# A change to a kernel

A Trainium2 kernel in raw Bass. Each change is traced through the code before it is run; then its result is given, and at the end why.

## The inputs

From the reference program:

~~~python
D_MODEL = 1024
BATCH = 1
SEQ = 256
DEPTH = 2
DEC_BATCH = 1
DEC_SEQ = 1024
PAST_LEN = 256
GRID_W = 64
N_HEADS = 16
HEAD_DIM = D_MODEL // N_HEADS
WIN_H = 8
WIN_W = 16
Q_BW = WIN_W
KEY_BW = 2 * WIN_W
CTX_QBLOCK = 128
D_FF = ((8 * D_MODEL // 3 + 255) // 256) * 256
N_BANDS = 16
PE_DIM = 1 + 2 * N_BANDS
FILT_W = 64
MOD_SHIFT = 0.05
DECAY_MIN = math.log(1e2) / 1.5
DECAY_MAX = math.log(1e2) / 0.3
N_HY = (DEPTH + 1) // 2
N_NA = DEPTH // 2
ALPHA = (2 * DEPTH) ** 0.25
BETA = (8 * DEPTH) ** -0.25
LN_EPS = 1e-5
kernel_name = "hyena_natten_deepnorm_dit_step"
_drawn_inputs = setup_inputs
def setup_inputs(seed: int = 0) -> dict:
    key = jax.random.key(seed)
    ks = iter(jax.random.split(key, 40))
    f32 = jnp.float32
    def nrm(shape, scale):
        return jax.random.normal(next(ks), shape, f32) * scale
    D = D_MODEL
    return {
        "x_prompt": nrm((BATCH, SEQ, D), 1.0),
        "x_sample": nrm((DEC_BATCH, DEC_SEQ, D), 1.0),
        "cache_k": nrm((DEC_BATCH, N_NA, N_HEADS, PAST_LEN, HEAD_DIM), 1.0),
        "cache_v": nrm((DEC_BATCH, N_NA, N_HEADS, PAST_LEN, HEAD_DIM), 1.0),
        "c": nrm((DEC_BATCH, D), 1.0),
        "c_ctx": nrm((D,), 1.0),
        "ada_w": nrm((DEPTH, D, 6 * D), 0.5 * D ** -0.5),
        "ada_b": nrm((DEPTH, 6 * D), 0.02),
        "ln1_g": 1.0 + nrm((DEPTH, D), 0.02),
        "ln1_b": nrm((DEPTH, D), 0.02),
        "ln2_g": 1.0 + nrm((DEPTH, D), 0.02),
        "ln2_b": nrm((DEPTH, D), 0.02),
        "ffn_w_in": nrm((DEPTH, D, 2 * D_FF), D ** -0.5),
        "ffn_w_out": nrm((DEPTH, D_FF, D), BETA * D_FF ** -0.5),
        "hy_w_in": nrm((N_HY, D, 3 * D), D ** -0.5),
        "hy_sconv_w": nrm((N_HY, 3, 3 * D), 3 ** -0.5),
        "hy_sconv_b": nrm((N_HY, 3 * D), 0.02),
        "hy_pe_w1": nrm((N_HY, PE_DIM, FILT_W), PE_DIM ** -0.5),
        "hy_pe_b1": nrm((N_HY, FILT_W), 0.02),
        "hy_pe_w2": nrm((N_HY, FILT_W, FILT_W), FILT_W ** -0.5),
        "hy_pe_b2": nrm((N_HY, FILT_W), 0.02),
        "hy_pe_w3": nrm((N_HY, FILT_W, 2 * D), FILT_W ** -0.5),
        "hy_sin_freq": 1.0 + nrm((N_HY, 2, FILT_W), 0.1),
        "hy_decay": jax.random.uniform(next(ks), (N_HY, 2 * D), f32, DECAY_MIN, DECAY_MAX),
        "hy_bias": nrm((N_HY, D), 1.0),
        "hy_w_out": nrm((N_HY, D, D), BETA * D ** -0.5),
        "na_w_qkv": nrm((N_NA, D, 3 * D), D ** -0.5),
        "na_rpb": nrm((N_NA, N_HEADS, 2 * WIN_H - 1, 2 * WIN_W - 1), 0.1),
        "na_w_out": nrm((N_NA, D, D), BETA * D ** -0.5),
    }
def setup_inputs(seed=0):
    import zlib
    import numpy as np
    out = dict(_drawn_inputs(seed))
    spreads = {}
    factors = {'cache_k': 8.0, 'cache_v': 7.547, 'na_rpb': 64.0}
    for name, (base, spread) in spreads.items():
        noise = np.random.default_rng([zlib.crc32(name.encode()), seed]).standard_normal(out[name].shape)
        drawn = base * np.exp(spread * noise) if base else spread * noise
        out[name] = __import__('jax').numpy.asarray(drawn.astype(out[name].dtype))
    for name, factor in factors.items():
        out[name] = (out[name] * factor).astype(out[name].dtype)
    return out
~~~

## The kernel

This version passes the check below. Parts that the changes do not touch are left out, as marked.

~~~python
import concourse.bass as bass
from concourse import mybir
from collections import namedtuple
from contextlib import ExitStack
import math
import numpy as np
F32 = mybir.dt.float32
F32R = mybir.dt.float32r
BF16 = mybir.dt.bfloat16
ALU = mybir.AluOpType
ACT = mybir.ActivationFunctionType
AX = mybir.AxisListType
# ... lines 13 to 20 left out
NH, HD = 16, 64
# ... lines 22 to 35 left out
def hyena_natten_step(nc, t):
    ctx = ExitStack()
    with ctx:
        names = [0]
        def sb(name, shape, dt=F32, where=ctx):
            names[0] += 1
            return where.enter_context(nc.sbuf_tensor(f"{name}_{names[0]}", shape, dt))
        def sem(name, where=ctx):
            names[0] += 1
            if where is ctx:
                return ctx.enter_context(nc.semaphore(f"{name}_{names[0]}"))
            handle = nc.alloc_semaphore(f"{name}_{names[0]}")
            stage_sems.append(handle)
            return handle
# ... lines 50 to 88 left out
        w_loaded = [sem("w_loaded0"), sem("w_loaded1")]
        w_hi, w_split, w_used = sem("w_hi"), sem("w_split"), sem("w_used")
        def at(c, i=None, n=0):
            return c if i is None or n == 0 else i * n + c
        def load_entry(sp, c, src, i=None, n=0, width=1024):
# ... lines 94 to 96 left out
        def split_hi(act, c, i=None, n=0, width=1024):
# ... lines 98 to 101 left out
            act.activation(wh[:, s, 0:width], raw[:, s, 0:width], ACT.Copy).then_inc(w_hi, 1)
# ... lines 103 to 119 left out
        def modulation(dve, done, layer, sc, sh, ln):
            m0 = layer * 48
            scale, shift = mod[:, m0 + sc * 8:m0 + sc * 8 + 8, :], mod[:, m0 + sh * 8:m0 + sh * 8 + 8, :]
            dve.tensor_scalar(aff[:, 0, :, :], scale, 1.0, None, ALU.add).then_inc(done, 1)
# ... lines 124 to 126 left out
            else:
                g = ln_p[:, ln, :].unsqueeze(2).to_broadcast([128, 8, 2])
                b = ln_p[:, ln + 1, :].unsqueeze(2).to_broadcast([128, 8, 2])
                dve.tensor_tensor(aff[:, 1, :, :], aff[:, 0, :, :], b, ALU.mult).then_inc(done, 1)
                dve.wait_ge(done, 2)
                dve.tensor_tensor(aff[:, 1, :, :], aff[:, 1, :, :], shift, ALU.add).then_inc(done, 1)
                dve.tensor_tensor(aff[:, 0, :, :], aff[:, 0, :, :], g, ALU.mult).then_inc(done, 1)
                dve.tensor_scalar(axs[:, :, :], ln_p[:, ln:ln + 2, :], ALPHA, None, ALU.mult).then_inc(done, 1)
# ... lines 135 to 137 left out
        with stage() as st:
# ... lines 139 to 160 left out
            negt = place("negt", REST + 16384, [128, 10])
            cvec = place("cvec", REST + 16448, [128, 8, 2])
            w1 = place("pe_w1", REST + 16512, [PE_DIM, FILT])
            w2 = place("pe_w2", REST + 16768, [FILT, FILT])
            fcol = place("fcol", REST + 17024, [FILT, 4])
            za = place("za", REST, [128, TOK])
            zb = place("zb", REST + 5120, [128, TOK])
            cb = place("silu_c", REST + 10240, [128, 2, 1024])
# ... lines 169 to 175 stand in the diff
            m_in, c_in, hdb_ok, mlp_mm, arg_ok, dve_s, hd_ok = [
                sem(n, st) for n in ("m_in", "c_in", "hdb_ok", "mlp_mm", "arg_ok", "dve_s", "hd_ok")]
            f_w = [sem(f"f_w{b}", st) for b in range(2)]
            g_out = [sem(f"g_out{b}", st) for b in range(4)]
            ag_in = [sem(f"ag_in{b}", st) for b in range(8)]
            x_in = [sem(f"x_in{k}", st) for k in range(KT)]
            dec_ok, pe_k, win_ok, ker_ok, pq_ok, ph_ok, pl_ok, dft, odd_ok, spec_ev, pe_c, mod_ok = [
                sem(n, st) for n in ("dec_ok", "pe_k", "win_ok", "ker_ok", "pq_ok", "ph_ok", "pl_ok", "dft", "odd_ok", "spec_ev",
                                 "pe_c", "mod_ok")]
            coef, xh_ok, xm_ok, xl_p, xl_v = [sem(n, st) for n in ("coef", "xh_ok", "xm_ok", "xl_p", "xl_v")]
# ... lines 186 to 194 stand in the diff
            def gbank(g):
                return pg[1][:, g % 2 * 512:g % 2 * 512 + 512]
            def basis_part(j, hl):
                return bas[j // 5][:, j % 5, hl, :]
            def made_in(s):
                q, j = s // 10, s % 10
                if q == 3 or j > 7:
                    return ()
# ... lines 203 to 211 left out
            def _(sp):
# ... lines 213 to 249 left out
                    sp.wait_ge(spec_ev, 1 + s + 1)
                    a = j // 2
                    for side, tile in enumerate((a, 4 + (a ^ 1)) if j < 8 else (8, 9)):
                        sp.dma_start(spec[tile, :, j % 2, 256 * q:256 * q + 256], gout[:, s % 4, side, :]).then_inc(g_out[s % 4], 16)
                    if s == 20:
                        load_entry(sp, ei, wsrc(ei))
                        load_entry(sp, ei + 1, wsrc(ei + 1))
                for b in range(4):
                    sp.wait_ge(g_out[b], 320)
# ... lines 259 to 265 stand in the diff
                load_ada(0)
                load_ada(1)
                for i in range(4):
                    for cc in range(2):
                        for role in range(3):
# ... lines 271 to 277 stand in the diff
                                sp.wait_ge(s_ok, i * 2 + (cc + 1))
# ... lines 279 to 286 stand in the diff
            def _(pool):
                pool.memset(meanw[:, :], 1.0 / D)
                pool.memset(eps[:, :], EPS)
                def basis_lo(j):
                    w = basis_width(j)
                    pool.wait_ge(w_hi, j + 1)
                    pool.tensor_tensor(basis_part(j, 1)[:, 0:w], raw[:, j % 2, 0:w], basis_part(j, 0)[:, 0:w].bitcast(F32),
                                       ALU.subtract).then_inc(w_split, 1)
                def pq_low(g):
# ... lines 296 to 307 left out
                        if g % 10:
                            pq_low(g - 1)
                        if g % 10 == 9:
                            pq_low(g)
                def x_low(k):
                    pool.wait_ge(xm_ok, k + 1)
                    pool.tensor_tensor(xk(k, 1), xr[k // 4][:, k % 4, 1, :], xk(k, 0).bitcast(F32),
                                       ALU.subtract).then_inc(xl_p, 1)
                split_lo(pool, ei)
# ... lines 317 to 325 stand in the diff
                    w = basis_width(j)
                    act.wait_ge(w_loaded[j % 2], 16 * (j // 2) + 16)
                    if j == 1:
                        act.wait_ge(pe_c, 16)
                    act.activation(basis_part(j, 0)[:, 0:w], raw[:, j % 2, 0:w], ACT.Copy).then_inc(w_hi, 1)
                def decay(q):
                    act.wait_ge(f_w[q % 2], 32 * (q // 2) + 32)
                    act.activation(dec[:, q % 2, :, :], dec[:, q % 2, :, :], ACT.Abs).then_inc(dec_ok, 1)
                    act.wait_ge(dec_ok, q + 1)
                def window(g):
                    if g >= 2:
                        act.wait_ge(pq_ok, g - 1)
                    act.activation(win[:, g % 2, :, :], dec[:, g // 10 % 2, :, :], ACT.Exp,
                                   scale=negt[:, g % 10:g % 10 + 1]).then_inc(win_ok, 1)
                def pq_high(g):
# ... lines 341 to 345 left out
                    act.activation(pq_h[g // 10 % 2][:, g % 10, :, :], pq[:, g % 2, :, :], ACT.Copy).then_inc(ph_ok, 1)
                def odd_half(s):
# ... lines 348 to 350 left out
                    act.activation(odd[:, s % 2, :], bank(s)[:, 256:512], ACT.Copy).then_inc(odd_ok, 1)
                def x_high(k):
# ... lines 353 to 357 left out
                    for p, (p0, p1) in enumerate(PARTS):
                        ins = act.activation(xk(k, 0)[:, p0:p1], xr[k // 4][:, k % 4, 1, p0:p1], ACT.Identity,
                                             scale=aff[:, 0, k, p:p + 1], bias=aff[:, 1, k, p:p + 1])
# ... lines 361 to 369 left out
                act.activation(hdb[:, 0, :], hd2[:, 0:128], ACT.Copy).then_inc(hd_ok, 1)
                act.activation(hdb[:, 1, :], hd2[:, LS:LS + 128], ACT.Copy).then_inc(hd_ok, 1)
# ... lines 372 to 392 left out
                        split_hi(act, ei + j)
                    odd_half(s)
                    if q == 3:
                        for k in X_AFTER.get(j, ()):
                            x_high(k)
                def high(i, cc, r):
                    b0, b1, src = TR[r]
                    act.wait_ge(tr, 1 + i * 6 + (3 * cc + r + 1))
# ... lines 401 to 406 stand in the diff
                    for cc in range(2):
# ... lines 408 to 415 stand in the diff
                                dst = za
                            elif role == 1:
                                act.wait_ge(x0_out, 1 + i * 32 + 16 * cc)
                                dst = zb
                            else:
                                act.wait_ge(s_out, i * 32 + (16 * cc + 16))
                                act.wait_ge(fold, i * 2 + (cc + 1))
                                dst = zb
# ... lines 424 to 430 stand in the diff
                dve.wait_ge(m_in, 64)
                for layer, (b, q) in enumerate(((0, 2), (1, 3))):
                    dve.wait_ge(mlp_mm, layer + 1)
                    dve.tensor_scalar(arg[:, :], ps_mlp[0:FILT, 0:TOK], fcol[:, b:b + 1],
                                      fcol[:, q:q + 1], ALU.add, ALU.mult).then_inc(dve_s, 1)
                    dve.wait_ge(dve_s, 5 * layer + 1)
                    dve.tensor_scalar(cyc[:, :], arg[:, :], 1.0 / (2 * math.pi), MAGIC, ALU.mult,
                                      ALU.add).then_inc(dve_s, 1)
# ... lines 439 to 441 left out
                    dve.scalar_tensor_tensor(arg[:, :], cyc[:, :], -TWO_PI_HI, arg[:, :], ALU.mult,
                                             ALU.add).then_inc(dve_s, 1)
                    dve.wait_ge(dve_s, 5 * layer + 4)
                    dve.scalar_tensor_tensor(arg[:, :], cyc[:, :], -TWO_PI_LO, arg[:, :], ALU.mult,
                                             ALU.add).then_inc(dve_s, 1)
# ... lines 447 to 452 left out
                dve.sem_inc(conv, 1)
                dve.sem_inc(tl_ok, 1)
                def generate(g):
# ... lines 456 to 458 left out
                    dve.scalar_tensor_tensor(ker, ker, 0.05, gbank(g), ALU.add, ALU.mult).then_inc(ker_ok, 1)
# ... lines 460 to 462 left out
                    dve.tensor_tensor(pq[:, g % 2, 0, :], win[:, g % 2, 0, :], win[:, g % 2, 1, :], ALU.add)
                    dve.tensor_tensor(pq[:, g % 2, 1, :], win[:, g % 2, 0, :], win[:, g % 2, 1, :],
                                      ALU.subtract).then_inc(pq_ok, 1)
                def combine(s):
# ... lines 467 to 471 left out
                    dve.tensor_tensor(gout[:, s % 4, 0, :], even, odd[:, s % 2, :], ALU.add)
                    if j % 2 == 0:
                        ins = dve.tensor_tensor(gout[:, s % 4, 1, :], even, odd[:, s % 2, :], ALU.subtract)
                    else:
                        ins = dve.scalar_tensor_tensor(gout[:, s % 4, 1, :], even, -1.0, odd[:, s % 2, :], ALU.mult, ALU.add)
                    ins.then_inc(spec_ev, 1)
                def x_low(k):
                    dve.wait_ge(xh_ok, k + 1)
                    r = xr[k // 4][:, k % 4, 1, :]
                    for p, (p0, p1) in enumerate(PARTS):
                        ins = dve.tensor_scalar(r[:, p0:p1], r[:, p0:p1], aff[:, 0, k, p:p + 1], aff[:, 1, k, p:p + 1],
                                                ALU.mult, ALU.add)
# ... lines 484 to 489 left out
                for s in range(40):
# ... lines 491 to 493 left out
                    if s == 20:
                        dve.wait_ge(pe_c, 16)
                        dve.tensor_tensor(mod[:, 0:16, :], pa[:, 0:32].rearrange("p (a b) -> p a b", b=2),
                                          adab[:, 0:16].unsqueeze(2).to_broadcast([128, 16, 2]), ALU.add).then_inc(mod_ok, 1)
                        dve.wait_ge(mod_ok, 1)
                        modulation(dve, coef, 0, SC1, SH1, None)
                    combine(s)
                    if q == 3:
                        for k in X_AFTER.get(j, ()):
                            x_low(k)
                def low(i, cc, r):
                    b0, b1, src = TR[r]
                    dve.wait_ge(th_ok, i * 6 + (3 * cc + r + 1))
# ... lines 507 to 529 stand in the diff
                            for n, (p0, p1) in enumerate(PARTS):
                                ins = dve.scalar_tensor_tensor(z[:, p0 + 1:p1], src[:, p0:p1 - 1], w[:, 0, 0:1],
                                                               z[:, p0 + 1:p1], ALU.mult, ALU.add)
                            ins.then_inc(cst, 1)
                            dve.wait_ge(cst, i * 6 + (j + 1))
                            for n, (p0, p1) in enumerate(PARTS):
                                ins = dve.scalar_tensor_tensor(z[:, p0:p1 - 1], src[:, p0 + 1:p1], w[:, 0, 2:3],
                                                               z[:, p0:p1 - 1], ALU.mult, ALU.add)
                            ins.then_inc(conv, 1)
                            if role == 1:
                                dve.wait_ge(conv, 1 + i * 6 + (j + 1))
                                dve.tensor_tensor(zb[:, :], zb[:, :], za[:, :], ALU.mult).then_inc(s_ok, 1)
                                dve.wait_ge(s_ok, i * 2 + (cc + 1))
                                for p0, p1 in PARTS:
                                    h = (p1 - p0) // 2
                                    back = zb[:, p1 - 1:p0 + h - 1:-1]
# ... lines 546 to 558 stand in the diff
                                              adab[:, 16:40].unsqueeze(2).to_broadcast([128, 24, 2]), ALU.add)
            @block.tensor
            def _(pe):
                def early_tile(m):
                    if m == 0:
                        pe.wait_ge(hd_ok, 1)
                    w = adw[m // 8][:, m % 8, :]
                    pe.wait_ge(ag_in[m // 2], 16)
                    for k in range(8):
                        last = pe.matmul(pa[:, 2 * m:2 * m + 2], w[:, k * 128:k * 128 + 128], silc[:, k, :],
# ... lines 569 to 624 left out
                def transposes(r):
                    b0, b1, dst = TR[r]
                    for b in range(b0, b1):
                        last = pe.transpose(dst[:, (b - b0) * 128:(b - b0) * 128 + 128], za[:, b * 128:b * 128 + 128],
                                            ident[:, :])
                    last.then_inc(tr, 1)
                for i in range(4):
                    for cc in range(2):
# ... lines 633 to 655 stand in the diff
        w0 = e0
        with stage() as st:
            base = (nc.sbuf_base + 31) // 32 * 32
            sb("arena_c", [128, 25600], F32, st)
            def place(name, at_byte, shape, dt=F32):
                return nc.alloc_sbuf_tensor_at(f"{name}_c", shape, dt, offset=base + at_byte).ap()
            ib_h = place("ib_hi", 0, [128, 18, 512], F32R)
            ib_l = place("ib_lo", 36864, [128, 18, 512], F32R)
# ... lines 664 to 672 left out
            g_in, y_out = [sem("g_in0", st), sem("g_in1", st)], [sem("y_out0", st), sem("y_out1", st)]
            pr_ok, y_ok = sem("pr_ok", st), sem("y_ok", st)
            b_in, bh_ok, bl_ok, sx_in, an_ok, yp_ok, ya, yb2, g_ok, ah_ok, al_ok = [
                sem(n, st) for n in ("b_in", "bh_ok", "bl_ok", "sx_in", "an_ok", "yp_ok", "ya", "yb", "g_ok", "ah_ok", "al_ok")]
            sx_in = [sx_in, sem("sx_in1", st)]
# ... lines 678 to 724 left out
            def _(pool):
                for f in range(10):
                    for hf in range(2):
                        pool.wait_ge(pr_ok, 2 * f + hf + 1)
                        pool.tensor_tensor(yb[:, hf, 0, :], yb[:, hf, 0, :], pr[:, 0, :], ALU.add)
# ... lines 730 to 741 left out
            def _(act):
                for f in range(10):
# ... lines 744 to 747 left out
                    if f < 5:
                        act.wait_ge(b_in, 16 * f + 16)
                        act.activation(piece(ib_h, f), raw_piece(f), ACT.Copy).then_inc(bh_ok, 1)
# ... lines 751 to 755 left out
                for c in range(8):
                    for j in range(3):
# ... lines 758 to 760 left out
                        if j == 1:
# ... lines 762 to 765 left out
                            act.activation(an[:, :], pi[c % 2][:, 512:1024], ACT.Copy).then_inc(an_ok, 1)
                        if j == 2:
                            act.activation(yt[:, LS:TOK], pi[c % 2][:, 1024:1280], ACT.Copy).then_inc(yp_ok, 1)
                    act.wait_ge(g_ok, c + 1)
                    act.activation(a_h[:, c, :], yt[:, :], ACT.Copy).then_inc(ah_ok, 1)
            @block.vector
            def _(dve):
                for f in range(10):
                    dve.wait_ge(w_used, ef0 + min(f, 8) + 1)
                    for hf in range(2):
# ... lines 776 to 782 left out
                        dve.tensor_tensor(yb[:, hf, 0, :], p, gsl[:, hf, 0, :], ALU.mult)
                        dve.tensor_tensor(pr[:, 0, :], m, gsl[:, hf, 1, :], ALU.mult)
                        dve.tensor_tensor(yb[:, hf, 1, :], m, gsl[:, hf, 0, :], ALU.mult)
                        dve.tensor_tensor(pr[:, 1, :], p, gsl[:, hf, 1, :], ALU.mult).then_inc(pr_ok, 1)
# ... lines 787 to 795 left out
                for c in range(8):
# ... lines 797 to 800 left out
                    dve.tensor_tensor(yt[:, 0:512], sym, an[:, :], ALU.add)
# ... lines 802 to 805 left out
                    dve.scalar_tensor_tensor(yt[:, :], sx[:, c % 2, 0:TOK], hb_p[:, c:c + 1],
                                             yt[:, :], ALU.mult, ALU.add).then_inc(yb2, 1)
                    dve.wait_ge(yb2, c + 1)
                    dve.tensor_tensor(yt[:, :], yt[:, :], sx[:, c % 2, TOK:2 * TOK], ALU.mult).then_inc(g_ok, 1)
# ... lines 810 to 813 left out
            def _(pe):
# ... lines 815 to 833 left out
                for c in range(8):
                    out = pi[c % 2]
                    for j in range(3):
# ... lines 837 to 839 left out
                        elif j == 0:
# ... lines 841 to 854 left out
        NORM = namedtuple("NORM", "units ends prod acc sq s2_ok s1_ok stat cst sd rc dg bc xc xn hi xm_ok lo")
        ORDER = (2, 0, 1)
        def stage_rest(layer, e0):
# ... lines 858 to 860 left out
            with stage() as st:
# ... lines 862 to 868 left out
                cb = place("silu_c", 40960, [128, 2, 1024])
# ... lines 870 to 881 left out
                acc_a = sb("ada_acc", [128, 10, 2], F32, st)
                pg = [st.enter_context(nc.psum_tensor(f"ps_r{layer}{g}", [128, 1536], F32)) for g in range(2)]
                px = st.enter_context(nc.psum_tensor(f"ps_x{layer}", [128, 1024], F32))
                x_in = [sem(f"x_in{k}", st) for k in range(KT)]
                xs_ok, coef1, coef2, xa_ok, y_out = [sem(n, st) for n in ("xs_ok", "coef1", "coef2", "xa_ok", "y_out")]
                silu, gated, hh_ok, hl_ok, out_mm, out_ok = [
                    sem(n, st) for n in ("silu", "gated", "hh_ok", "hl_ok", "out_mm", "out_ok")]
                cb_in, cb_ok, aw_in, ad_ok, aw_in2, ad_ok2, md_ok, md_r = [
                    sem(n, st) for n in ("cb_in", "cb_ok", "aw_in", "ad_ok", "aw_in2", "ad_ok2", "md_ok", "md_r")]
                aw_in = [aw_in, sem("aw_in1", st)]
# ... lines 892 to 895 left out
                n1, n2 = [NORM(u, e, *[sem(f"n{v}_{f}", st) for f in NORM._fields[2:]])
# ... lines 897 to 915 left out
                def _(sp):
# ... lines 917 to 919 left out
                    def load_ada(n):
                        if n >= 2:
                            sp.wait_ge(ad_ok, 2 * n - 2)
                        sp.dma_start((aw, aw2)[n % 2][:, :], t["ada_t"][24 + n, :, :]).then_inc(aw_in[n % 2], 16)
# ... lines 924 to 928 left out
                    if layer == 0:
                        sp.dma_start(cb0[:, :, :], t["crow"]).then_inc(cb_in, 16)
                        load_ada(0)
                        load_ada(1)
                    for m in range(7):
                        load_entry(sp, e0 + 3 + m, wsrc(e0 + 3 + m - wsh))
                        if layer == 0 and 1 <= m <= 3:
                            load_ada(2 * m)
                            load_ada(2 * m + 1)
# ... lines 938 to 940 left out
                    def step_in(i, e, r):
                        for j in range(4):
                            load_entry(sp, e + 2 + j, wsrc(at(e + 2 + j - wsh, r, 12)), r, 12)
                            if layer == 0 and r is None and j == 1:
                                sp.wait_ge(n1.stat, 3)
                                sp.dma_start(cb[:, :, :], t["crow"]).then_inc(cb_in, 16)
                                sp.wait_ge(ad_ok, 16)
                                sp.dma_start(aw[:, :], t["ada_t"][32, :, :]).then_inc(aw_in2, 16)
                            elif layer == 0 and r is not None:
# ... lines 950 to 952 left out
                                elif j < 3:
# ... lines 954 to 975 left out
                def _(pe):
                    def stat(ln, ci):
                        c0, c1 = CHUNKS[ORDER[ci]]
                        tiles = width(ci) // 128
# ... lines 980 to 984 left out
                        for v, s in enumerate((s1, s2)):
                            for n in range(tiles):
                                o = 512 + 2 * (v * tiles + n)
# ... lines 988 to 995 left out
                    def out_unit(m, ci):
# ... lines 997 to 1009 left out
                        last.then_inc(w_used if ci == 2 else n1.prod, 1)
# ... lines 1011 to 1057 left out
                    def last_unit(m, ci):
# ... lines 1059 to 1069 left out
                        last.then_inc(w_used if ci == 2 and m % 4 == 3 else n2.prod, 1)
# ... lines 1071 to 1083 left out
                def _(act):
# ... lines 1085 to 1097 left out
                    def modulate(ln, ci, ks):
                        c0, c1 = CHUNKS[ORDER[ci]]
                        p = int(c0 >= LS)
                        for k in ks:
                            q = 8 * ci + k
                            act.wait_ge(ln.xn, q + 1)
                            act.activation(a_h[:, k, c0:c1], xt[:, k, c0:c1], ACT.Identity,
                                           scale=aff[:, 0, k, p:p + 1], bias=aff[:, 1, k, p:p + 1]).then_inc(ln.hi, 1)
                            if q >= 2:
                                act.wait_ge(ln.lo, q - 1)
                            act.activation(xm[:, q % 2, 0:c1 - c0], xt[:, k, c0:c1], ACT.Identity,
                                           scale=aff[:, 0, k, p:p + 1], bias=aff[:, 1, k, p:p + 1]).then_inc(ln.xm_ok, 1)
                    def final(ci, ks):
                        c0, c1 = CHUNKS[ORDER[ci]]
                        for k in ks:
                            act.wait_ge(n2.xn, 8 * ci + k + 1)
                            act.activation(xt[:, k, c0:c1], xt[:, k, c0:c1], ACT.Identity, scale=ln_p[:, 4 * layer + 2, k:k + 1],
                                           bias=ln_p[:, 4 * layer + 3, k:k + 1]).then_inc(xa_ok, 1)
                    for k in range(KT):
                        act.wait_ge(x_in[k], 16)
                        if layer == 0:
                            act.activation(xt[:, k, :], xt[:, k, :], ACT.Copy, scale=ALPHA).then_inc(xs_ok, 1)
                        else:
                            act.activation(xt[:, k, :], xt[:, k, :], ACT.Identity, scale=axs[:, 0, k:k + 1],
# ... lines 1122 to 1124 left out
                    if layer == 0:
                        act.wait_ge(cb_in, 16)
                        act.activation(cb0[:, :, :], cb0[:, :, :], ACT.Silu).then_inc(cb_ok, 1)
# ... lines 1128 to 1149 left out
                    def step_in(i, e, r):
                        for k in range(2):
# ... lines 1152 to 1157 left out
                            act.activation(hh[:, i % 2, k, :], sg[:, :], ACT.Copy).then_inc(hh_ok, 1)
                            split_hi(act, e + 3 + 2 * k, r, 12)
                            if r is None:
                                for n in range(4 * k, 4 * k + 4):
                                    act.activation(xt[:, n, :], xt[:, n, :], ACT.Identity, scale=axs[:, 0, n:n + 1],
                                                   bias=axs[:, 1, n:n + 1]).then_inc(xa_ok, 1)
                                if layer == 0 and k == 0:
                                    act.wait_ge(cb_in, 32)
                                    act.activation(cb[:, :, :], cb[:, :, :], ACT.Silu).then_inc(cb_ok, 1)
# ... lines 1167 to 1190 left out
                def _(pool):
                    def add_x(ln, m, ci):
# ... lines 1193 to 1195 left out
                        if m:
# ... lines 1197 to 1200 left out
                            pool.tensor_tensor(s1[:, c0:c1], prev, xt[:, m, c0:c1], ALU.add).then_inc(ln.s1_ok, 1)
                    def low(ln, ci, ks):
                        c0, c1 = CHUNKS[ORDER[ci]]
                        for k in ks:
                            q = 8 * ci + k
                            pool.wait_ge(ln.hi, q + 1)
                            pool.wait_ge(ln.xm_ok, q + 1)
                            pool.tensor_tensor(a_l[:, k, c0:c1], xm[:, q % 2, 0:c1 - c0], a_h[:, k, c0:c1].bitcast(F32),
                                               ALU.subtract).then_inc(ln.lo, 1)
# ... lines 1210 to 1218 left out
                    low(n1, 0, range(4))
                    add_x(n1, 7, 1)
                    low(n1, 0, range(4, 8))
                    add_x(n1, 6, 2)
                    split_lo(pool, ef)
                    low(n1, 1, range(4))
                    add_x(n1, 7, 2)
                    split_lo(pool, ef + 1)
                    low(n1, 1, range(4, 8))
                    low(n1, 2, range(8))
# ... lines 1229 to 1239 left out
                    for ci in range(3):
                        for m in range(8):
# ... lines 1242 to 1244 left out
                            if ci and m >= 4 and not last_layer:
                                low(n2, ci - 1, range(2 * m - 8, 2 * m - 6))
                    if not last_layer:
                        low(n2, 2, range(8))
                @block.vector
                def _(dve):
                    def accumulate(ln, m, ci):
# ... lines 1252 to 1256 left out
                        else:
                            dve.wait_ge(ln.prod, sum(u not in ln.ends for u in ln.units[:n + 1]))
                        tile = layer * 48 + (G1 if ln is n1 else G2) * 8 + m
                        dve.scalar_tensor_tensor(xt[:, m, c0:c1], bank(n, c1 - c0), mod[:, tile, p:p + 1],
                                                 xt[:, m, c0:c1], ALU.mult, ALU.add).then_inc(ln.acc, 1)
                    def add_square(ln, m, ci):
# ... lines 1263 to 1265 left out
                        if m:
# ... lines 1267 to 1269 left out
                            dve.tensor_tensor(s2[:, c0:c1], s2[:, c0:c1], sq[:, a % 2, 0:c1 - c0],
                                              ALU.add).then_inc(ln.s2_ok, 1)
                    def variance(ln, ci):
# ... lines 1273 to 1276 left out
                        dve.tensor_tensor(cv[:, 0:w], cm[:, 0:w], cm[:, 0:w], ALU.mult).then_inc(ln.cst, 1)
# ... lines 1278 to 1281 left out
                    def inverse(ln, ci):
                        w = width(ci) // 64
                        tiles = w // 2
# ... lines 1285 to 1289 left out
                        dve.scalar_tensor_tensor(diag[:, 0:tiles, :], ident[:, :].unsqueeze(1).to_broadcast([128, tiles, 128]),
                                                 float(D), cr[:, 0:w:2].unsqueeze(2).to_broadcast([128, tiles, 128]),
                                                 ALU.mult, ALU.mult).then_inc(ln.dg, 1)
                    def normalise(ln, ci, k0):
# ... lines 1294 to 1301 left out
                        for k in (k0, k0 + 1):
                            dve.wait_ge(ln.xc, 8 * ci + k + 1)
                            dve.tensor_tensor(xt[:, k, c0:c1], xt[:, k, c0:c1], px[:, 512:512 + c1 - c0],
                                              ALU.mult).then_inc(ln.xn, 1)
                    def ada_row(n, w, vec, done, r=None):
                        for q in range(2):
                            if n or q or r is not None:
                                dve.wait_ge(done, at(2 * n + q + (r is not None), r, 20))
                            dve.tensor_tensor_reduce(out=px[:, :], in0=w[:, :], in1=vec[:, q, :], scale=1.0, scalar=0.0,
                                                     op0=ALU.mult, op1=ALU.add,
                                                     accum_out=acc_a[:, n, q:q + 1]).then_inc(done, 1)
# ... lines 1313 to 1315 left out
                    for m in range(6):
# ... lines 1317 to 1321 left out
                        if layer == 0 and 1 <= m <= 4:
                            for n in (2 * m - 2, 2 * m - 1):
                                if n == 0:
                                    dve.wait_ge(cb_ok, 1)
                                dve.wait_ge(aw_in[n % 2], 16 * (n // 2) + 16)
                                ada_row(n, (aw, aw2)[n % 2], cb0, ad_ok)
                    dve.wait_ge(xs_ok, KT)
                    if layer == 0:
                        dve.wait_ge(ad_ok, 16)
                        dve.tensor_tensor(mod[:, 40:48, :], acc_a[:, 0:8, :],
                                          adab[:, 40:48].unsqueeze(2).to_broadcast([128, 8, 2]), ALU.add).then_inc(md_ok, 1)
# ... lines 1333 to 1352 left out
                    def step_in(i, e, r):
                        for k in range(2):
                            if layer == 0 and r is not None:
                                if i == 1 and k == 0:
                                    dve.wait_ge(cb_ok, 2)
                                for n in ((0, 1, 2), (3, 4))[k]:
                                    n += 5 * (i - 1)
                                    dve.wait_ge(aw_in2, at(16 * n + 16, r, 160))
                                    ada_row(n, aw, cb, ad_ok2, r)
                                if i == 2 and k == 1:
                                    dve.wait_ge(ad_ok2, at(21, r, 20))
                                    tiles = bass.ds(at(48, r, 10), 10)
                                    dve.tensor_tensor(mod[:, tiles, :], acc_a[:, :, :],
                                                      adab[:, tiles].unsqueeze(2).to_broadcast([128, 10, 2]),
                                                      ALU.add).then_inc(md_r, 1)
                            dve.wait_ge(w_used, at(e + 2 * k + 2, r, 12))
                            dve.wait_ge(silu, at(2 * i + k + 1, r, 4))
                            dve.tensor_tensor(sg[:, :], sg[:, :], pg[1][:, 0:TOK], ALU.mult).then_inc(gated, 1)
                    def step_out(i, e, r):
# ... lines 1372 to 1375 left out
                        for m in range(8):
# ... lines 1377 to 1382 left out
                            for p, (p0, p1) in enumerate(PARTS):
                                ins = dve.scalar_tensor_tensor(xt[:, m, p0:p1], pg[m % 2][:, p0:p1], gate[:, p:p + 1],
                                                               xt[:, m, p0:p1], ALU.mult, ALU.add)
# ... lines 1386 to 1407 left out
        def stage_qkv(e0):
            with stage() as st:
# ... lines 1410 to 1418 left out
                c_in, z_out = [[sem(f"{n}{j}", st) for j in range(2)] for n in ("c_in", "z_out")]
                ch_ok, cl_ok, c_out, zf_ok, zh_ok, zl_ok, v_mm, vh_ok, vl_ok, vf_ok = [
                    sem(n, st) for n in ("ch_ok", "cl_ok", "c_out", "zf_ok", "zh_ok", "zl_ok", "v_mm", "vh_ok", "vl_ok", "vf_ok")]
                v_out = [sem("v_out0", st), sem("v_out1", st)]
# ... lines 1423 to 1502 left out
                def _(act):
                    act.sem_inc(z_out[0], 1)
                    act.sem_inc(z_out[1], 1)
                    for n in range(4):
                        act.wait_ge(c_in[n % 2], 16 * (n // 2) + 16)
                        act.activation(vwh[:, n, :], zf[:, n % 2, 0:1024], ACT.Copy).then_inc(ch_ok, 1)
                    def tile(i, j, kind):
# ... lines 1510 to 1516 left out
                        act.activation(zf[:, j, :], pg[j][:, 0:TOK], ACT.Copy,
                                       scale=1.0 if kind else -HD ** -0.5).then_inc(zf_ok, 1)
                        act.wait_ge(zf_ok, i * 2 + (n + 1))
                        if kind == 0:
                            act.activation(blocked(zh[:, j, 0:LS]), zf[:, j, 0:LS].rearrange("p (r j c) -> p r j c", j=4, c=16),
                                           ACT.Copy)
                            act.activation(zh[:, j, LS:TOK], zf[:, j, LS:TOK], ACT.Copy).then_inc(zh_ok, 1)
                        else:
                            act.activation(zh[:, j, :], zf[:, j, :], ACT.Copy).then_inc(zh_ok, 1)
# ... lines 1526 to 1534 left out
                    for k in range(KT):
                        c = EV + k
                        act.wait_ge(w_loaded[c % 2], 16 * (c // 2) + 16)
                        act.activation(vwh[:, k, :], raw[:, c % 2, :], ACT.Copy).then_inc(w_hi, 1)
                    tile(3, 0, 1)
                    tile(3, 1, 1)
                    for n in range(20):
# ... lines 1542 to 1548 left out
                        elif m >= 2 and h == 0:
                            act.wait_ge(v_out[m % 2], 16 * (m // 2))
                        act.activation(zv[m % 2][:, 4 * h:4 * h + 4, 0, :],
                                       pv[h][:, :].rearrange("p (n d) -> p n d", d=128), ACT.Copy).then_inc(vh_ok, 1)
                        if m >= 8:
                            act.activation(zf[:, m % 2, 512 * h:512 * h + 512], pv[h][:, :], ACT.Copy).then_inc(vf_ok, 1)
# ... lines 1555 to 1611 left out
        with stage() as st:
# ... lines 1613 to 1628 left out
            kq_in = [sem("kq_in0", st), sem("kq_in1", st)]
            b_in = [sem("bias_in0", st), sem("bias_in1", st)]
            v_in = [sem(f"v_in{n}", st) for n in range(6)]
            m_in, mk_ok, bm_ok, turn, turn_v = [sem(n, st) for n in ("m_in", "mk_ok", "bm_ok", "turn", "turn_v")]
            s_mm, sm_ok, p_exp, rr_ok, pn_ok = [sem(n, st) for n in ("s_mm", "sm_ok", "p_exp", "rr_ok", "pn_ok")]
            tl_mm, tc_mm, hl_ok, hc_ok, ll_ok, lc_ok, pv_mm, oh_ok, ol_ok = [
                sem(n, st) for n in ("tl_mm", "tc_mm", "hl_ok", "hc_ok", "ll_ok", "lc_ok", "pv_mm", "oh_ok", "ol_ok")]
# ... lines 1636 to 1679 left out
            def _(sp):
# ... lines 1681 to 1695 left out
                def load_v(pair, n):
# ... lines 1697 to 1701 left out
                    elif n == 4:
# ... lines 1703 to 1816 left out
            def _(act):
                def exps(i, u):
                    p, q = pb[:, u % U % 3, 0:width(u)], stat[:, u % 4, :]
                    act.wait_ge(sm_ok, unit_at(i, u + 1))
                    act.activation(p, p, ACT.Exp, scale=-1.0, bias=q[:, 0:1], accum_out=q[:, 1:2]).then_inc(p_exp, 1)
                def high_local(i, u):
# ... lines 1823 to 1825 left out
                    act.activation(p_loc(pth, u), ps_l[u % 2][:, 0:384].rearrange("p (b n) -> p b n", n=128),
                                   ACT.Copy).then_inc(hl_ok, 1)
                def high_ctx(i, g):
# ... lines 1829 to 1831 left out
                    act.activation(p_ctx(pth, g), ps_c[:, :].rearrange("p (b n) -> p b n", n=128),
                                   ACT.Copy).then_inc(hc_ok, 1)
                def out_high(i, g):
                    act.wait_ge(pv_mm, group_at(i, PV0 + g + 1))
                    dst, src = views(a_h, i, g)
                    act.activation(dst, src, ACT.Copy).then_inc(oh_ok, 1)
                def prologue():
                    for n in range(2):
                        act.wait_ge(m_in, 16 * n + 16)
                        act.activation(mask[:, :, :].rearrange("p a b -> p (a b)")[:, 1152 * n:1152 * n + 1152],
                                       pb[:, :, :].rearrange("p a b -> p (a b)")[:, 0:1152], ACT.Copy).then_inc(mk_ok, 1)
# ... lines 1843 to 1860 left out
            def _(pool):
# ... lines 1862 to 1874 left out
                def norm(i, u):
# ... lines 1876 to 1878 left out
                    pool.tensor_scalar(p, p, stat[:, u % 4, 2:3], 1.0, ALU.mult, ALU.mult).then_inc(pn_ok, 1)
# ... lines 1880 to 1895 left out
            def _(dve):
                def minima(i, u):
# ... lines 1898 to 1907 left out
                    dve.tensor_tensor_reduce(out=pb[:, u % U % 3, 0:w], in0=ps_s[u % 2][:, 0:w], in1=bm[:, u % 2, 0:w],
                                             scale=1.0, scalar=3.0e38, op0=ALU.add, op1=ALU.min,
                                             accum_out=stat[:, u % 4, 0:1]).then_inc(sm_ok, 1)
# ... lines 1911 to 1956 left out
def host_layout(inputs):
# ... lines 1958 to 1971 left out
    conv = np.concatenate([g["hy_sconv_w"][0], g["hy_sconv_b"]], 0).reshape(4, 3, 8, 128)[:, [1, 2, 0]]
    conv = conv.transpose(3, 2, 1, 0).reshape(128, 96)
    ln = np.stack([g[n][l] for l in range(2) for n in ("ln1_g", "ln1_b", "ln2_g", "ln2_b")]).reshape(8, 8, 128)
    out["par"] = np.concatenate([conv, ln.transpose(2, 0, 1).reshape(128, 64), cols(g["hy_bias"][0]),
# ... lines 1976 to 2027 left out
    def tiles(w):
        return w.reshape(8, 128, -1, 128).transpose(2, 1, 0, 3).reshape(-1, 128, 1024)
    w_in = tiles(g["hy_w_in"][0]).reshape(3, 8, 128, 1024)[[1, 2, 0]].transpose(1, 0, 2, 3).reshape(24, 128, 1024)
    def ffn(l):
        inn = tiles(g["ffn_w_in"][l]).reshape(2, FC, 2, 128, 1024).transpose(1, 2, 0, 3, 4).reshape(FC, 4, 128, 1024)
# ... lines 2033 to 2038 left out
    out["w_all"] = np.concatenate([np.stack(filt), w_in, np.stack(fwd), tiles(g["hy_w_out"][0]), ffn(0),
                                   tiles(w_qkv[:, :2 * D]), w_qkv[:, 2 * D:].reshape(8, 128, 1024),
                                   tiles(g["na_w_out"][0]), ffn(1)])
# ... lines 2042 to 2075 left out
~~~

## The check

Each version is built for the chip and then run in the instruction-level simulator with its race detector on. The run must end, and the outputs must be finite and agree with the reference within bounds. A version can fail by a data race, a semaphore race, a deadlock, NaN or inf, wrong values, a read of memory that it has not written, or a refusal by the build. The simulator fills memory that was never written with NaN and refuses most reads of bytes that still belong to an earlier tile.

## Change 1, to the kernel above

~~~diff
--- before.py
+++ after.py
@@ -169,7 +169,7 @@
             acc_a = place("ada_acc", REST + 18432, [128, 24, 2])
             tail = [place(f"t_tail{b}", base_a + 40960 * b, [128, 10, D]) for b in range(2)]
             awr = [tail[b][:, 0:8, 896:1024] for b in range(2)]
-            junk = tail[0][:, 0:8, 768:896]
+            prod = [tail[b][:, 0:8, 768:896] for b in range(2)]
             pg = [st.enter_context(nc.psum_tensor(f"ps_in{g}", [128, 1536], F32)) for g in range(2)]
             pt = st.enter_context(nc.psum_tensor("ps_tr", [128, 512], F32))
             pa = st.enter_context(nc.psum_tensor("ps_ad", [128, 512], F32))
@@ -186,9 +186,10 @@
             z_ok, conv, cst, s_ok, fold, tr, th_ok, tl_ok, s_out, x0_out, a_in, cb_in, cb_ok, ad_ok = [
                 sem(n, st) for n in ("z_ok", "conv", "cst", "s_ok", "fold", "tr", "th_ok", "tl_ok", "s_out", "x0_out",
                                  "a_in", "cb_in", "cb_ok", "ad_ok")]
+            ad_p = sem("ad_p", st)
             a_in = [a_in, sem("a_in1", st)]
             block = st.enter_context(nc.Block())
-            TR = ((0, 4, pt), (4, 8, pt), (8, 10, pa))
+            TR = ((0, 4, pt), (4, 8, pa), (8, 10, pt))
             ps_mlp = pg[1]
             def bank(s):
                 return pg[0][:, s % 3 * 512:s % 3 * 512 + 512]
@@ -259,7 +260,7 @@
                 sp.sem_inc(x0_out, 1)
                 def load_ada(n):
                     if n >= 2:
-                        sp.wait_ge(ad_ok, 2 * n - 2)
+                        sp.wait_ge(ad_p, 2 * n - 2)
                     sp.dma_start(awr[n % 2], t["ada_t"][n, :, :].rearrange("p (a k) -> p a k", k=128)).then_inc(a_in[n % 2], 16)
                 sp.wait_ge(dft, 40)
                 sp.dma_start(cb[:, :, :], t["crow"]).then_inc(cb_in, 16)
@@ -271,7 +272,7 @@
                             j = 3 * cc + role
                             load_entry(sp, ei + 2 + j, wsrc(i * 6 + (ei + 2 + j)), i, 6)
                             if i < 3:
-                                for n in ((2, 3), (4,), ())[role]:
+                                for n in ((2, 3), (4,), (5,))[role]:
                                     if 8 * i + 4 * cc + n < 24:
                                         load_ada(8 * i + 4 * cc + n)
                             if role == 2:
@@ -279,8 +280,6 @@
                                 sp.dma_start(s_d[i * 2 + cc, :, :], zb[:, :]).then_inc(s_out, 16)
                         sp.wait_ge(conv, 1 + i * 6 + (3 * cc + 3))
                         sp.dma_start(x0_d[i * 2 + cc, :, :], zb[:, :]).then_inc(x0_out, 16)
-                        if 8 * i + 4 * cc + 5 < 24:
-                            load_ada(8 * i + 4 * cc + 5)
                 sp.wait_ge(s_out, 128)
                 sp.wait_ge(x0_out, 1 + 128)
             @block.gpsimd
@@ -317,9 +316,21 @@
                 split_lo(pool, ei + 1)
                 for k in range(0, KT, 2):
                     x_low(k)
+                def ada_products(n):
+                    if n == 0:
+                        pool.wait_ge(cb_ok, 1)
+                    pool.wait_ge(a_in[n % 2], 16 * (n // 2) + 16)
+                    for q in range(2):
+                        if n:
+                            pool.wait_ge(ad_ok, 2 * n + q - 1)
+                        pool.tensor_tensor(prod[q], awr[n % 2], cb[:, q, :].rearrange("p (a k) -> p a k", k=128),
+                                           ALU.mult).then_inc(ad_p, 1)
                 for i in range(4):
                     for j in range(6):
                         split_lo(pool, ei + 2 + j, i, 6)
+                        if i < 3:
+                            for n in ((0, 1), (2,), (3,))[j % 3]:
+                                ada_products(8 * i + 4 * (j // 3) + n)
             @block.scalar
             def _(act):
                 def basis_hi(j):
@@ -401,6 +412,10 @@
                     act.activation(t_h[:, b0:b1, slice(i * 256 + 128 * cc, i * 256 + 128 * cc + 128)],
                                    src[:, 0:128 * (b1 - b0)].rearrange("p (b c) -> p b c", c=128),
                                    ACT.Copy).then_inc(th_ok, 1)
+                def ada_sums(n):
+                    for q in range(2):
+                        act.wait_ge(ad_p, 2 * n + q + 1)
+                        act.activation(prod[q], prod[q], ACT.Copy, accum_out=acc_a[:, n, q:q + 1]).then_inc(ad_ok, 1)
                 act.wait_ge(cb_in, 16)
                 act.activation(cb[:, :, :], cb[:, :, :], ACT.Silu).then_inc(cb_ok, 1)
                 for i in range(4):
@@ -408,8 +423,16 @@
                         for role in range(3):
                             j = 3 * cc + role
                             split_hi(act, ei + 2 + j, i, 6)
+                            if i < 3:
+                                for n in ((), (0, 1), (2,))[role]:
+                                    ada_sums(8 * i + 4 * cc + n)
+                                if role == 0 and cc + i:
+                                    ada_sums(8 * i + 4 * cc - 1)
+                            elif j == 0:
+                                ada_sums(23)
                             if role == 2:
                                 high(i, cc, 0)
+                                high(i, cc, 1)
                             act.wait_ge(w_used, i * 6 + (ei + j + 1))
                             if role == 0:
                                 act.wait_ge(tr, 1 + i * 6 + 3 * cc)
@@ -424,7 +447,6 @@
                             tile = conv_p[:, i * 6 + j:i * 6 + j + 1, :]
                             act.activation(dst[:, :], pg[j % 2][:, 0:TOK], ACT.Identity,
                                            scale=tile[:, 0, 1:2], bias=tile[:, 0, 3:4]).then_inc(z_ok, 1)
-                        high(i, cc, 1)
                         high(i, cc, 2)
             @block.vector
             def _(dve):
@@ -507,23 +529,13 @@
                     cs = slice(i * 256 + 128 * cc, i * 256 + 128 * cc + 128)
                     dve.tensor_tensor(t_l[:, b0:b1, cs], src[:, 0:128 * (b1 - b0)].rearrange("p (b c) -> p b c", c=128),
                                       t_h[:, b0:b1, cs].bitcast(F32), ALU.subtract).then_inc(tl_ok, 1)
-                def ada_rows(tiles):
-                    for n in tiles:
-                        if n == 0:
-                            dve.wait_ge(cb_ok, 1)
-                        dve.wait_ge(a_in[n % 2], 16 * (n // 2) + 16)
-                        for q in range(2):
-                            if n or q:
-                                dve.wait_ge(ad_ok, 2 * n + q)
-                            dve.tensor_tensor_reduce(out=junk, in0=awr[n % 2], in1=cb[:, q, :].rearrange("p (a k) -> p a k", k=128),
-                                                     scale=1.0, scalar=0.0, op0=ALU.mult, op1=ALU.add,
-                                                     accum_out=acc_a[:, n, q:q + 1]).then_inc(ad_ok, 1)
                 for i in range(4):
                     for cc in range(2):
                         for role in range(3):
                             j = 3 * cc + role
                             if role == 2:
                                 low(i, cc, 0)
+                                low(i, cc, 1)
                             z, src = (za, zb, zb)[role], pg[j % 2]
                             w = conv_p[:, i * 6 + j:i * 6 + j + 1, :]
                             dve.wait_ge(z_ok, i * 6 + (j + 1))
@@ -546,13 +558,7 @@
                                     dve.tensor_tensor(za[:, p0:p0 + h], zb[:, p0:p0 + h], back, ALU.add)
                                     ins = dve.tensor_tensor(za[:, p0 + h:p1], zb[:, p0:p0 + h], back, ALU.subtract)
                                 ins.then_inc(fold, 1)
-                            if i < 3 and role < 2:
-                                n = 8 * i + 4 * cc
-                                ada_rows(range(n, n + 2) if role == 0 else range(n + 2, n + 3))
-                        low(i, cc, 1)
                         low(i, cc, 2)
-                        if i < 3:
-                            ada_rows(range(8 * i + 4 * cc + 3, 8 * i + 4 * cc + 4))
                         if i == 3 and cc == 0:
                             dve.wait_ge(ad_ok, 48)
                             dve.tensor_tensor(mod[:, 16:40, :], acc_a[:, :, :],
@@ -633,23 +639,21 @@
                         for role in range(3):
                             j = 3 * cc + role
                             pe.wait_ge(w_split, i * 6 + (ei + j + 1))
-                            if j >= 2:
+                            if i * 6 + j >= 2:
                                 pe.wait_ge(conv, 1 + i * 6 + (j - 1))
-                            elif role < 2:
-                                pe.wait_ge(conv, 1 + i * 6)
                             for k in range(KT):
                                 if j == 0:
                                     x_done(pe, k)
                                 if role == 2 and k == 7:
                                     pe.wait_ge(fold, i * 2 + (cc + 1))
-                                    pe.wait_ge(tl_ok, 1 + i * 6 + (3 * cc - 1))
+                                    pe.wait_ge(tl_ok, 1 + i * 6 + 3 * cc)
                                     transposes(0)
+                                    transposes(1)
                                 last = products(pe, ei + j, [(k, xk(k, 0), xk(k, 1), pg[j % 2])], CHUNKS,
                                                 k == 0, k == KT - 1)
                                 if k == KT - 1:
                                     last.then_inc(w_used, 1)
                         pe.wait_ge(tl_ok, 1 + i * 6 + (3 * cc + 1))
-                        transposes(1)
                         transposes(2)
         e0 = E_FILT + E_IN
         ef0, e0 = e0, e0 + E_FWD
~~~

### Trace

1. Hunks in order.
- `junk` becomes `prod[0]`, `prod[1]`: columns 768:896, rows 0:8 of both tails.
- New semaphore `ad_p`; `TR` puts part 1 in `pa` and part 2 in `pt`.
- `load_ada` waits on `ad_p` instead of `ad_ok`.
- `load_ada(8i+4cc+5)` moves into role 2, before the `s_ok` wait.
- Pool gains `ada_products`, writing `prod[q]`.
- Scalar gains `ada_sums`, writing `prod[q]` and `acc_a`.
- `high(i, cc, 1)` moves ahead of the role 2 evacuation.
- Vector loses `ada_rows`; `low(i, cc, 1)` moves up.
- Tensor: the `conv` waits are rewritten, and `transposes(1)` moves next to `transposes(0)` behind a larger `tl_ok` count.

2. Space. `prod[0]` is the old `junk` region. `prod[1]` lies in `tail[1]`, beside `awr[1]` (columns 896:1024). Both are carved from existing storage, so nothing grows. First writer: Pool, after `a_in[0]` reaches 16. That load is issued after `sp.wait_ge(dft, 40)`, so earlier transform work on those bytes is ordered by the same chain as `awr`. Closed as far as printed placement goes.

3. Later use of those columns. Is `prod` live when `high` and `low` write columns 768:896? The slice start `i * 256 + 128 * cc` is 640 at i=2, cc=1, and 768 at i=3, cc=0. `ada_sums(23)` is issued at i=3, j=0. `high(3,0,0)` waits on `tr`, which follows `fold`, which follows `z_ok` increments that Scalar makes after those sums. ScalarE's queue is strict FIFO. Vector's `low` follows `th_ok`. Closed.

4. PSUM transposes. Part 0 goes to `pt`, part 1 to `pa`, part 2 to `pt`. Parts 0 and 1 wait for `tl_ok >= 1 + 6i + 3cc`: at i=0, cc=1 that is 4, the initial 1 plus three lows, so both banks are drained. Part 2 waits for one more, 5, meaning `low(0,1,0)` has finished with `pt`. Each low waits on `th_ok`, so Scalar's read of the bank is finished too. Part 1 is 512 fp32 wide and `pa` holds 512. At cc=0 the count is 1, the initial increment, and `pa`'s modulation read precedes x coefficients. Closed.

5. The `conv` waits. Global entry g = 6i+j reuses the `pg` half of g-2. The wait is `1 + 6i + j - 1 = g`. Completion of g-2 makes `conv` equal 1 + (g-1) = g. At i=1, j=0 that is 6, and entry 4 makes it 6. For g = 0 and 1 the removed wait was `conv >= 1`, met by the early `dve.sem_inc(conv, 1)` before the forty combines, so it did not order their reads. Closed.

6. `prod` hand-off. Product (n,q) waits for `ad_ok >= 2n+q-1`; sum (n-1,q) brings `ad_ok` to 2(n-1)+q+1, the same value. Sum (n,q) waits for `ad_p >= 2n+q+1`, the product's own increment. `load_ada(n)` waits for `2n-2`, both products of n-2. The counts are exact, so no race appears on `prod` or `awr`. Sum order on Scalar: 0,1 in role 1, 2 in role 2, 3 in the next role 0, and 23 at i=3. All 24 occur, reaching 48.

7. Exact counts do not show that every queue can advance. The first trip, i=0, cc=0, is traced across engines.
- Sync, role 0: `load_entry(ei+2)`. Then from `((2, 3), (4,), (5,))[role]`, `load_ada(2)` waits for `ad_p >= 2`, and `load_ada(3)` waits for `ad_p >= 4`.
- Sync, role 1: only after that, `load_entry(ei+3)`.
- Pool, role 0: `split_lo(ei+2)`, then `ada_products(0)` and `ada_products(1)`.
- Scalar, role 0: `split_hi(ei+2)`, no sums because `((), (0, 1), (2,))[0]` is empty and `cc + i` is 0, then the evacuation.
- Scalar, role 1: `split_hi(ei+3)`, then `ada_sums(0)`.

8. Does `ad_p` reach 4 before Sync must issue entry ei+3? Product 0 has no `ad_ok` wait and brings `ad_p` to 2, so `load_ada(2)` goes. Product (1,0) waits for `ad_ok >= 2*1+0-1 = 1`. The only source of that count is `ada_sums(0)` on Scalar, since Vector's `ada_rows` is gone. `ad_p` stays at 2.

9. Can Scalar reach `ada_sums(0)`? Its role 1 first executes `split_hi(act, ei + 2 + j, i, 6)` with j=1, reading `raw` for entry ei+3. The wait inside that helper is on an omitted line. It has to cover the arrival of that entry; the printed `basis_hi` and value-weight code use `w_loaded[c % 2]` at `16 * (c // 2) + 16`. The printed loads before the loop are ei and ei+1 at s=20. Entry ei+2 is issued at j=0, and ei+3 only at j=1. Entry ei+1, of the same parity, leaves the semaphore 16 short.

10. The cycle is therefore: Sync at `load_ada(3)` needs `ad_p` 4; Pool at product (1,0) needs `ad_ok` 1; Scalar at `split_hi(ei+3)` needs the load of ei+3; Sync issues that load after `load_ada(3)`. Could another queue break it? Tensor and Vector increment neither `ad_p`, `ad_ok` nor `w_loaded` here. Formerly Vector performed rows 0 and 1 after role 0's convolution, which did not need entry ei+3, so the same Sync order could advance.

11. Remaining places. Pool's multiply takes SBUF operands only, and Scalar's accumulator output is a form used in `exps`, though with `Exp`; the Trainium skill page "ScalarE activation tables: per-element evaluation and per-set limits" says accumulation sums the fp32 results along the free dim whichever table is read. The role 2 placement of `high(i, cc, 1)` is safe, since Tensor issues both transposes before its last product and up to that product waits on neither high of that pass.

12. Weighing: data ordering on `prod`, `awr`, `pt`, `pa` and `pg` holds. The four-step wait cycle arises on the first pass, on every schedule, before any output of this stage. The forecast is a hang.

Verdict before the run: it deadlocks (chance of passing: 3 in 100).

### Result

The version deadlocked.

~~~text
DeadlockException: Deadlock detected!
simulate(): machine quiescent with 20 timeline(s) still parked — deadlock:
  core 0 I-1055: parked on SemWait { wait: SyncWait { sync_type: semaphore, id: 101, ant_name: Some("w_loaded1_15"), wait_mode: sem_ge_imm, wait_value: Some(112), wait_reg: None }, receive_overhead_ns: 4 }
  core 0 I-1856: parked on SemWait { wait: SyncWait { sync_type: semaphore, id: 151, ant_name: Some("z_ok_66"), wait_mode: sem_ge_imm, wait_value: Some(2), wait_reg: None }, receive_overhead_ns: 7 }
  core 0 I-284: parked on SemWait { wait: SyncWait { sync_type: semaphore, id: 165, ant_name: Some("ad_p_80"), wait_mode: sem_ge_imm, wait_value: Some(4), wait_reg: None }, receive_overhead_ns: 0 }
[cut]
~~~

## Trying a fix

Steps 7 to 10 found this cycle. `ad_p_80` at 4 is Sync's `load_ada(3)`; `w_loaded1_15` at 112, 16 * (13 // 2) + 16, is most likely Scalar's split of entry 13, ei+3; `z_ok_66` at 2 is Vector awaiting role 1. The message is cut.

~~~diff
--- before.py
+++ after.py
@@ -423,8 +423,11 @@
                         for role in range(3):
                             j = 3 * cc + role
+                            if i < 3 and role == 1:
+                                ada_sums(8 * i + 4 * cc)
+                                ada_sums(8 * i + 4 * cc + 1)
                             split_hi(act, ei + 2 + j, i, 6)
                             if i < 3:
-                                for n in ((), (0, 1), (2,))[role]:
-                                    ada_sums(8 * i + 4 * cc + n)
+                                if role == 2:
+                                    ada_sums(8 * i + 4 * cc + 2)
                                 if role == 0 and cc + i:
                                     ada_sums(8 * i + 4 * cc - 1)
~~~

Sums 0 and 1 of each group now precede the role 1 split, so products 0 to 2 can finish and Sync can pass `load_ada(3)` and `load_ada(4)` before the entries they hold back. Sum 2 precedes the wait on `s_out`, and sum 3 stays behind an entry already issued. Sum order and all counts are unchanged. The remaining risk lies in the unprinted waits of the split helpers and in earlier users of `prod[1]`, which the hang may have hidden. Chance of passing: 85 in 100.

The patched version passed the check.

The run confirms that moving the two sums ends the hang; the patched version was not run on a chip. It cures the fault: Scalar gives the `ad_ok` counts before it needs the entry that Sync holds back, and no wait is weakened. It gives up Scalar's split of the role 1 entry ahead of those sums. In Scalar's order they now stand right after role 0's evacuation. `prod[1]` held in the simulator.

## Why change 1 failed

The rule comes from the code: each queue stops at its first unmet wait, so with Sync's order kept, a sum that Sync must see finished before it issues an entry's load must stand ahead of Scalar's wait for that entry. In the passing kernel Vector's `ada_rows` made rows 0 and 1 after the role 0 convolution, needing no entry ei+3. A chip would hang too (not run); the Trainium skill's "Debugging Trainium Hangs" names unsatisfiable semaphore waits as a cause.

The trace in hindsight. The forecast was right, and steps 7 to 10 decided it. Step 9 rested on the omitted wait in `split_hi`; the printed 112 fits it, 16 above the 96 that entry 11 gives. Step 12 is false in "before any output of this stage": the `spec` stores are already complete, since Sync passed `sp.wait_ge(g_out[b], 320)` on four semaphores, 80 stores. What had not happened is any `s_d` or `x0_d` store. Steps 2 and 3 lean on left-out lines for who else uses the tails; the patched version, with the same placement, fits them in the simulator.

To carry over. When work moves from one engine to another and its semaphore counts stay exact, walk the first pass queue by queue: check that no wait ahead of a load needs work that some queue reaches only after that load has arrived.
